# A change to a kernel

A Trainium2 kernel in raw Bass. Each change is traced through the code before it is run; then its result is given, and at the end why.

## The inputs

From the reference program:

~~~python
D_MODEL = 1024
BATCH = 1
SEQ = 256
DEPTH = 2
DN_ALPHA = (2.0 * DEPTH) ** 0.25
DN_BETA = (8.0 * DEPTH) ** -0.25
LN_EPS = 1e-5
NEG_INF = -1e30
D_FF = 256 * ((8 * D_MODEL // 3 + 255) // 256)
MACARON_WEIGHT = 0.5
CONV_CH = D_MODEL
CONV_WIDTH = 31
SSM_D_INNER = D_MODEL
SSM_HEAD_DIM = 64
SSM_HEADS = SSM_D_INNER // SSM_HEAD_DIM
SSM_GROUPS = 4
SSM_HEADS_PER_GROUP = SSM_HEADS // SSM_GROUPS
SSM_STATE = 128
SSM_CONV_WIDTH = 4
SSM_CHUNK = 256
SSM_CONV_DIM = SSM_D_INNER + 2 * SSM_GROUPS * SSM_STATE
NSA_HEAD_DIM = 64
NSA_HEADS = D_MODEL // NSA_HEAD_DIM
NSA_KV_HEADS = 4
NSA_GQA = NSA_HEADS // NSA_KV_HEADS
CMP_LEN = 32
CMP_STRIDE = 16
CMP_HIDDEN = 2 * NSA_HEAD_DIM
SEL_BLOCK = 64
N_SELECT = 16
WINDOW = 512
Q_BLOCK = 64
FORCED_SCORE = 1e4
ROPE_THETA = 10000.0
N_BRANCH = 3
A_IN = 2 * CONV_CH
B_IN = 2 * SSM_D_INNER + 2 * SSM_GROUPS * SSM_STATE + SSM_HEADS
C_IN = NSA_HEADS * NSA_HEAD_DIM + 6 * NSA_KV_HEADS * NSA_HEAD_DIM + 3 * NSA_HEADS
def setup_inputs(seed=0):
    out = dict(first_inputs(seed))
    for name, value in second_inputs(seed + 1).items():
        if name != "x":
            out[name + "_2"] = value
    return out
def setup_inputs(seed=0):
    import zlib
    import numpy as np
    out = dict(_drawn_inputs(seed))
    spreads = {}
    factors = {'ada_b': 8.0,
     'conv_a_b': 8.0,
     'norm_a_g': 8.0,
     'norm_a_b': 8.0,
     'ssm_conv_b': 8.0,
     'ssm_a_log': 2.668,
     'ssm_d': 6.433,
     'ssm_norm_w': 8.0,
     'cmp_pe_k': 8.0,
     'cmp_pe_v': 8.0,
     'cmp_k_w1': 8.0,
     'cmp_k_w2': 8.0,
     'cmp_v_w1': 4.925,
     'cmp_v_w2': 4.173,
     'norm_mix_2': 3.054,
     'att_q_norm_2': 8.0,
     'att_k_norm_2': 8.0,
     'att_sinks_2': 61.792,
     'm_head_norm_2': 7.019}
    for name, (base, spread) in spreads.items():
        noise = np.random.default_rng([zlib.crc32(name.encode()), seed]).standard_normal(out[name].shape)
        drawn = base * np.exp(spread * noise) if base else spread * noise
        out[name] = __import__('jax').numpy.asarray(drawn.astype(out[name].dtype))
    for name, factor in factors.items():
        out[name] = (out[name] * factor).astype(out[name].dtype)
    return out
~~~

## The kernel

This version passes the check below. Parts that the changes do not touch are left out, as marked.

~~~python
from contextlib import ExitStack
import numpy as np
import concourse.bass as bass
from concourse import mybir
F32 = mybir.dt.float32
F32R = mybir.dt.float32r
BF16 = mybir.dt.bfloat16
ALU = mybir.AluOpType
ACT = mybir.ActivationFunctionType
AX = mybir.AxisListType.X
P = 128
S = 256
D = 1024
ND = D // P
DEPTH = 2
RING = 9
# ... lines 17 to 20 left out
NF2 = FF2 // P
# ... lines 22 to 57 left out
E_GATE = 19
E_BR = E_GATE + 16
E_OUT = E_BR + 8
E_FFN = E_OUT + 8
N2 = E_FFN + 2 * NF2
# ... lines 63 to 84 left out
MIX2 = E_BR
def offsets(parts):
    at, out = 0, {}
# ... lines 88 to 96 left out
CON = offsets([("ident", 128), ("mean", 128), ("ones", 128), ("neg", 128), ("tri", 384), ("eps", 1), ("eps2", 1),
# ... lines 98 to 101 left out
def constants():
    f = np.float32
    p = np.arange(P)
    con = np.zeros((P, CON["all"]), f)
    def put(a, off, name, v):
        a[:, off[name]:off[name] + v.shape[1]] = v
    put(con, CON, "ident", np.eye(P, dtype=f))
    put(con, CON, "mean", np.full((P, P), 1.0 / D, f))
    put(con, CON, "ones", np.ones((P, P), f))
    put(con, CON, "neg", np.where(p[None, :] > p[:, None], NEG, 0.0))
    tri = (p[:, None] <= p[None, :]).astype(f)
# ... lines 113 to 119 stand in the diff
    for m in range(P):
        d = m % 64
        rot[m + 32 if d < 32 else m - 32, m] = -1.0 if d < 32 else 1.0
    dup = np.zeros((2, P, P), f)
    for par in range(2):
        for m in range(P):
            dup[par, par * 64 + m % 64, m] = 1.0
    put(con1, CON1, "rot", rot)
    put(con1, CON1, "dup", np.concatenate([dup[0], dup[1]], 1))
    put(con1, CON1, "rdup", np.concatenate([rot @ dup[0], rot @ dup[1]], 1))
    half = 32
# ... lines 131 to 139 left out
    put(con2, CON2, "blk", np.kron(np.eye(2), np.full((64, 64), 1.0 / 64)))
# ... lines 141 to 160 left out
class Modulation:
    def __init__(self, sem):
        self.landed = [sem(f"ada_landed{k}") for k in range(ND)]
        self.used, self.summed, self.columns = sem("ada_used"), sem("ada_summed"), sem("ada_columns")
        self.rows, self.mixed = sem("ada_rows"), sem("ada_mixed")
    def group(self, l, stage, it=0):
        return l * 9 + 2 + 3 * stage + it
    def summed_group(self, l, q, it):
        return l * 6 + 2 + 3 * q + it
class Stream:
    def __init__(self, per_layer, landed, done, base=0):
        self.n, self.landed, self.done, self.base = per_layer, landed, done, base
    def first(self, l):
        return self.base + l * self.n
    def slot(self, l, i):
        return (self.first(l) + i) % RING
    def landed_value(self, l, i, rounds=0):
# ... lines 178 to 183 stand in the diff
    sq=40, var=5, sd=5, sg=8, glu=8, copied=23, aconv=8, xconv=16, xsilu=16, kpe=2, rotp=12, rope=12,
    gelu=1, kc1=1, kcr=1, kc2=1, kcmp=1, vb=1, vbc=1, anrs=8, anorm=8, pv=8, outsg=3, gcopy=24, outm=24, dtexp=1, dtv=1,
    dtt=1, dttc=1, acs=1, acsc=1, xt=4, xdt=4, cb=4, cbm=4, bc=16, ee=16, arg=16, mm=16, yh=16, ysil=8, bnorm=8,
    cs=2, csr=2, cmx=2, cex=2, cp=2, ct=2, ptc=2, sc=16, nmx=16, ex=16, pr=16, tr=16, ptt=16, oc=4, vtt=2)
# ... lines 188 to 194 stand in the diff
    return (DEPTH * SIGNALS1[name] if name in SHARED else 0) + l * SIGNALS2[name] + k
class Buffers:
    pass
def memory(nc, ctx):
    def sb(name, n, dt=F32):
        return ctx.enter_context(nc.sbuf_tensor(name, [P, n], dt))
    def typed_twice(name, n):
        with nc.sbuf_tensor(name, [P, n], F32) as whole:
            pass
        return whole, sb(name + "_parts", n, F32R)
    m = Buffers()
    def tiles(a, n):
# ... lines 207 to 213 left out
    m.h, m.uhi = tiles(h[:], ND), tiles(hparts[:], ND)
    u, ulo = typed_twice("u", ND * S)
    m.u, m.ulo = tiles(u[:], ND), tiles(ulo[:], ND)
# ... lines 217 to 232 left out
    kv, kvr = typed_twice("kv", 2048)
# ... lines 234 to 241 left out
    m.con = sb("con", CON["all"])
    m.con_of = lambda name, n=P, at=0: m.con[:, CON[name] + at:CON[name] + at + n]
# ... lines 244 to 257 left out
    m.uhi_ffn = tiles(acr[:], ND)
    m.sq = tiles(eb[:], ND)
    m.silu = tiles(pt[:, 0:768], 3)
    slots = lambda a, places: [a[:, at:at + S] for at in places]
    HID, HIDHI = (768, 1024, 1360), (1664, 1920, 2256)
    m.hid, m.hidlo, m.hidhi = slots(pt, HID), slots(ptr, HID), slots(ptr, HIDHI)
    m.apad = tiles(ap_[:], ND)
    m.merged = tiles(ap_[:, 0:ND * S], ND)
    m.oT_hi, m.oT_lo = tiles(xp_parts[:, 0:2048], ND), tiles(qr_parts[:], ND)
    m.merged_hi, m.merged_lo = tiles(xp_parts[:, 2048:4096], ND), tiles(xc_parts[:, 0:2048], ND)
    m.ac = tiles(ac[:], ND)
    m.oT = m.ac
    m.xpad = tiles(xp[:], NXB)
    m.xdt = xp[:, 0:2048].rearrange("p (a f) -> p a f", a=2)
    m.yb = tiles(xp[:, 2048:4096], ND)
    m.xc = tiles(xc[:], NXB)
    m.pcmp = cmp_[:, 0:1024].rearrange("p (a h n) -> p a h n", a=2, h=16)
    m.ptc = cmp_[:, 1024:2048].rearrange("p (g t) -> p g t", g=4)
    m.z = tiles(z[:], ND)
# ... lines 277 to 292 left out
    m.nmx = small[:, 436:444].rearrange("p (b r) -> p b r", b=2)
# ... lines 294 to 307 left out
    m.gate2 = tiles(xp[:, 0:4096], 16)
# ... lines 309 to 316 left out
    m.ptt = pt[:].rearrange("p (b k r q) -> p b k r q", b=4, k=2, r=4)
# ... lines 318 to 330 left out
    m.ow = kv[0:4, 0:2048].rearrange("p (k t) -> p k t", k=8)
# ... lines 332 to 340 left out
    m.ps = ctx.enter_context(nc.psum_tensor("ps", [P, 8, 512], F32))
    return m
def chunk_of(m, i):
    at = ((m.first + i) % RING) * 1024
# ... lines 345 to 348 left out
    at = ((m.first + i) % HIGH) * 1024
    return m.high[:, at:at + 1024]
def low_of(m, i):
    at = ((m.first + i) % RING) * 1024
    return m.low[:, at:at + 1024]
def product3(mm, out, m, i, k, xh, xl, start, stop, cols=(0, P), **kw):
    a, b = k * P + cols[0], k * P + cols[1]
    hi, lo = high_of(m, i)[:, a:b], low_of(m, i)[:, a:b]
    mm(out, hi, xh, start=start, stop=False, **kw)
    mm(out, hi, xl, start=False, stop=False, **kw)
    return mm(out, lo, xh, start=False, stop=stop, **kw)
# ... lines 360 to 370 left out
def two(ps, bank, a=0, n=256):
    return ps[:, bank, a:a + 2 * n].rearrange("p (n t) -> p n t", n=2)
def stream_weights(sp, m, source, stream):
# ... lines 374 to 378 left out
    whole = DEPTH * stream.n // RING
# ... lines 380 to 390 left out
        last = mm(m.ps[:, 7, j:j + 1], m.ada_acc[:, j * P:(j + 1) * P], m.con_of("ones", 1), start=True, stop=True)
# ... lines 392 to 401 left out
        last = nc.tensor.transpose(m.ps[:, 3, a * P:(a + 1) * P], m.ada_rows[:, a * P:(a + 1) * P], m.con_of("ident"))
    return last
def tensor1(nc, t, m, sem, stream, ada):
    ps, con = m.ps, m.con_of
    landed, done = stream.landed, stream.done
    mm = nc.tensor.matmul
    def layer(l):
        m.first = stream.first(l)
        at = lambda name, k: l * SIGNALS1[name] + k
        landed_at = lambda i, rounds=0: stream.landed_value(l, i, rounds)
        done_at = lambda i, rounds=0: stream.done_value(l, i, rounds)
# ... lines 413 to 434 left out
        def ffn(q, cb):
# ... lines 436 to 439 left out
            def up(i, f, fk):
                for c in range(2):
                    t.wait_ge(sem["lo"], at("lo", 2 * NF * q + 2 * fk + c + 1))
# ... lines 443 to 446 left out
            def up_first(i):
                t.wait_ge(sem["lo"], at("lo", 2 * NF * q + 2))
                ends = pair_by_tiles(t, mm, m, [ps[:, 4 + 2 * c, c * S:(c + 1) * S] for c in range(2)], (i, i + 1),
                                     m.uhi_ffn, m.ulo, lambda k: t.wait_ge(sem["uhi"], at("uhi", 28 * q + k + 1)),
                                     lambda k: t.wait_ge(sem["ulo"], at("ulo", 28 * q + k + 1)))
                ends[0].then_inc(done, 1)
                ends[1].then_inc(done, 1)
            def down(i, f, fk, last=False):
                t.wait_ge(sem["lo_g"], at("lo_g", q * (NF + FRONT) + fk + 1))
                t.wait_ge(sem["hidlo"], at("hidlo", q * NF + fk + 1))
# ... lines 457 to 478 left out
        for n in range(8):
# ... lines 480 to 483 left out
            if n == 0:
                low_made(C_GLU + 1)
                ends = pair_by_tiles(t, mm, m, [ps[:, unit(3 * c), c * S:(c + 1) * S] for c in range(2)], (C_GLU, C_GLU + 1),
                                     m.uhi, m.ulo, lambda k: t.wait_ge(sem["uhi"], at("uhi", 8 + k + 1)),
                                     lambda k: t.wait_ge(sem["ulo"], at("ulo", 8 + k + 1)))
# ... lines 489 to 493 left out
            if n == 2:
                t.wait_ge(ada.rows, l + 1)
# ... lines 496 to 538 left out
        def project_gate_a(n):
# ... lines 540 to 544 left out
            elif n >= 2:
                t.wait_ge(sem["gcopy"], at("gcopy", n - 1))
# ... lines 547 to 554 left out
        def project_a(n):
            if n == 0:
                t.wait_ge(sem["gcopy"], at("gcopy", 8))
# ... lines 558 to 651 left out
        for a in range(2):
            t.wait_ge(sem["xdt"], at("xdt", 2 * a + 2))
            for h in range(16):
                lo = 64 * (h % 2)
# ... lines 656 to 660 left out
        t.wait_ge(sem["outm"], at("outm", 3))
# ... lines 662 to 677 left out
        for h in range(16):
# ... lines 679 to 683 left out
            if h < 15:
                if r == 0:
                    if g == 0:
                        t.wait_ge(sem["csr"], at("csr", 2))
                    else:
                        t.wait_ge(sem["outm"], at("outm", 4 + g))
                elif r == 1:
                    t.wait_ge(sem["cbm"], at("cbm", g + 1))
                elif r == 2:
                    if g == 0:
                        t.wait_ge(sem["arg"], at("arg", 1))
                    else:
                        t.wait_ge(sem["gcopy"], at("gcopy", 8 + 2 * g))
                else:
                    t.wait_ge(sem["gcopy"], at("gcopy", 9 + 2 * g))
# ... lines 699 to 715 left out
            if h == 15:
                for k in range(2):
                    if k == 0:
                        t.wait_ge(sem["gcopy"], at("gcopy", 15))
# ... lines 720 to 730 left out
        def scores(i):
            g, a, b = i // 4, (i // 2) % 2, i % 2
            kl = P * (a + 1)
            if i >= 2:
                t.wait_ge(sem["ex"], at("ex", i - 1))
            for r in range(4):
                h = 4 * g + r
                lo = 64 * (h % 2)
                last = mm(score_view(ps, i, a)[:, place_of(r)], m.qr[lo:lo + 64, h // 2, a * P:(a + 1) * P],
                          m.kr[lo:lo + 64, b, g, 0:kl], start=True, stop=True)
            last.then_inc(sem["sc"], 1)
        def turn(i):
            a = (i // 2) % 2
            t.wait_ge(sem["pr"], at("pr", i + 1))
            if i >= 1:
                t.wait_ge(sem["ptt"], at("ptt", i))
# ... lines 747 to 750 left out
            last.then_inc(sem["tr"], 1)
        def values(i2):
            g, a = i2 // 2, i2 % 2
            o = ps[:, 0, :].rearrange("p (i t) -> p i t", i=2)
            if a == 0:
                if g >= 1:
                    t.wait_ge(sem["oc"], at("oc", g))
                for i in range(2):
                    mm(o[:, i], m.vb[:, g, i], m.ptc[:, g], start=i == 0, stop=False, skip_group_check=True)
            t.wait_ge(sem["ptt"], at("ptt", 2 * i2 + 2))
            for b in range(2):
                for k in range(a + 1):
                    for par in range(2):
                        last = mm(o[64 * par:64 * par + 64, :, a * P:(a + 1) * P],
                                  m.vt[:, b, k, g * 64:(g + 1) * 64],
                                  m.ptt[:, (2 * i2 + b) % 4, k, 2 * par:2 * par + 2], start=False, stop=a == 1 and b == 1 and k == 1,
                                  skip_group_check=True)
            last.then_inc(sem["pv"], 1)
# ... lines 769 to 778 left out
        def split_output(i, out, xh, xl, ready):
            t.wait_ge(sem["lo_m"], at("lo_m", mix1(i) - FRONT + 1))
            for k in range(ND):
                if ready is not None:
                    t.wait_ge(sem["ulo"], at("ulo", ready(k)))
# ... lines 784 to 788 left out
        t.wait_ge(sem["outm"], at("outm", 8))
        t.wait_ge(sem["gcopy"], at("gcopy", 16))
# ... lines 791 to 797 left out
        for i in range(16):
            if i + 2 < 16:
                scores(i + 2)
            if i == 0:
                t.wait_ge(sem["gcopy"], at("gcopy", 17))
                gate_product(2, 1)
                t.wait_ge(sem["ysil"], at("ysil", 8))
                t.wait_ge(sem["gcopy"], at("gcopy", 18))
            elif i % 2 == 0 and i <= 10:
                t.wait_ge(sem["outm"], at("outm", 8 + i // 2))
                gate_product(2 + i // 2, 1)
            elif i % 2 == 1:
                if i <= 11:
                    t.wait_ge(sem["gcopy"], at("gcopy", 19 + i // 2))
                else:
                    t.wait_ge(sem["outm"], at("outm", 8 + i // 2))
# ... lines 814 to 816 left out
            if i == 14:
                t.wait_ge(sem["ex"], at("ex", 15))
                t.wait_ge(sem["oc"], at("oc", 3))
# ... lines 820 to 825 left out
        t.wait_ge(sem["ex"], at("ex", 16))
# ... lines 827 to 829 left out
        t.wait_ge(sem["oc"], at("oc", 4))
# ... lines 831 to 833 left out
        for n in range(4, 8):
            t.wait_ge(sem["outm"], at("outm", 13 + n))
            split_output(C_PC + n, ps[:, unit(j), 0:S], m.oT_hi, m.oT_lo, (lambda k: 16 + k // 2 + 1) if n == 4 else None)
            j += 1
        for n in range(8):
            if n < 4:
                t.wait_ge(sem["outm"], at("outm", 21 + n))
# ... lines 841 to 856 left out
def scalar1(nc, a, m, sem, stream, ada, par_source, aside, con_source, con_b, next_hi):
    ps, con = m.ps, m.con_of
    landed, done = stream.landed, stream.done
    act = nc.scalar.activation
    def layer(l):
        m.first = stream.first(l)
        at = lambda name, k: l * SIGNALS1[name] + k
        landed_at = lambda i, rounds=0: stream.landed_value(l, i, rounds)
        done_at = lambda i, rounds=0: stream.done_value(l, i, rounds)
        par = lambda name, at=0, n=1: m.par[:, PAR1[name] + at:PAR1[name] + at + n]
        bank = lambda j: 4 + j % 4
        def high(i, rounds=0):
            made = next_hi if i >= N1 and l == DEPTH - 1 else sem["hi"]
            act(high_of(m, i), chunk_of(m, i), ACT.Copy).then_inc(made, 1)
# ... lines 871 to 879 left out
        def whole_h(i):
            for n in range(ND):
                a.wait_ge(sem["whole"], at("whole", 8 * i + n + 1))
                last = act(m.h[:, n], m.h[:, n], ACT.Identity, bias=m.entry[:, 32 * i + 24 + n:32 * i + 25 + n])
            last.then_inc(sem["based"], 1)
        def later_high(i, rounds=0):
            a.wait_ge(landed[stream.slot(l, i)], landed_at(i, rounds))
            a.wait_ge(done, done_at(i - HIGH, rounds))
# ... lines 888 to 894 left out
                a.wait_ge(sem["hid"], at("hid", q * NF + fk + 1))
                act(m.hidhi[f % 3], m.hid[f % 3], ACT.Copy).then_inc(sem["hidhi"], 1)
# ... lines 897 to 1012 left out
            act(m.gate_a[:, n], ps[:, 2 + n % 2, 0:S], ACT.Copy).then_inc(sem["gcopy"], 1)
# ... lines 1014 to 1036 left out
        act(m.gate_a[:], m.gate_a[:], ACT.Sigmoid).then_inc(sem["outsg"], 1)
# ... lines 1038 to 1068 left out
                    ACT.Copy).then_inc(sem["gcopy"], 1)
# ... lines 1070 to 1083 left out
        last.then_inc(sem["outsg"], 1)
        a.wait_ge(sem["var"], at("var", 3))
        act(m.sd, ps[:, 0, 0:S], ACT.Sqrt, bias=con("eps", 1)).then_inc(sem["sd"], 1)
        def exps(i):
            k = (i // 2) % 2
            a.wait_ge(sem["nmx"], at("nmx", i + 1))
            if i >= 2:
                a.wait_ge(sem["tr"], at("tr", i - 1))
            for r in range(4):
                last = act(m.e[:, i % 2, r, 0:P * (k + 1)], score_view(ps, i, k)[:, r], ACT.Exp,
                           bias=m.nmx[:, i % 2, r:r + 1], accum_out=m.sums[:, i % 2, r:r + 1])
            last.then_inc(sem["ex"], 1)
        def turned(i):
            k = (i // 2) % 2
            a.wait_ge(sem["tr"], at("tr", i + 1))
            if i >= 4:
                a.wait_ge(sem["pv"], at("pv", (i - 4) // 2 + 1))
            act(m.ptt[:, i % 4, 0:k + 1].rearrange("p k r q -> p k (r q)"), ps[:, 2:3 + k, :], ACT.Copy)\
                .then_inc(sem["ptt"], 1)
        def heads_out(g):
            a.wait_ge(sem["pv"], at("pv", 2 * g + 2))
            act(m.oT_hi[:, 2 * g:2 * g + 2], two(ps, 0), ACT.Copy).then_inc(sem["uhi"], 1)
            act(m.oT[:, 2 * g:2 * g + 2], two(ps, 0), ACT.Copy).then_inc(sem["oc"], 1)
        def merged_high(n):
            a.wait_ge(sem["outm"], at("outm", 16 + n + 1))
# ... lines 1109 to 1111 left out
            act(m.gate_c[:, n], ps[:, bank_, 0:S], ACT.Copy).then_inc(sem["gcopy"], 1)
# ... lines 1113 to 1133 left out
        act(m.gate_c[:], m.gate_c[:], ACT.Sigmoid).then_inc(sem["outsg"], 1)
# ... lines 1135 to 1160 left out
        last = nc.vector.tensor_scalar(m.ada_acc, m.ada[k], c, None, ALU.mult)
    else:
        last = nc.vector.scalar_tensor_tensor(m.ada_acc, m.ada[k], c, m.ada_acc, ALU.mult, ALU.add)
# ... lines 1164 to 1174 left out
def affine(nc, v, m, i, g, b):
    tt, ts = nc.vector.tensor_tensor, nc.vector.tensor_scalar
# ... lines 1177 to 1187 left out
def vector1(nc, v, m, sem, stream, ada, squared):
    ps, con = m.ps, m.con_of
    landed, done = stream.landed, stream.done
    tt, ts, stt = nc.vector.tensor_tensor, nc.vector.tensor_scalar, nc.vector.scalar_tensor_tensor
    def layer(l):
        m.first = stream.first(l)
        at = lambda name, k: l * SIGNALS1[name] + k
        landed_at = lambda i, rounds=0: stream.landed_value(l, i, rounds)
        done_at = lambda i, rounds=0: stream.done_value(l, i, rounds)
        par = lambda name, at=0, n=1: m.par[:, PAR1[name] + at:PAR1[name] + at + n]
        c1 = lambda name, n=P, at=0: m.conb[:, CON1[name] + at:CON1[name] + at + n]
        bank = lambda j: 4 + j % 4
# ... lines 1200 to 1202 left out
            tt(low_of(m, i), chunk_of(m, i), high_of(m, i), ALU.subtract).then_inc(sem["lo"], 1)
# ... lines 1204 to 1220 left out
                .then_inc(sem["ulo"], 1)
# ... lines 1222 to 1224 left out
                    .then_inc(sem["whole"], 1)
# ... lines 1226 to 1231 left out
        def centre(k, src, bank_, k0, dst=None):
# ... lines 1233 to 1239 left out
        def norm(at, bank_, dst=None):
# ... lines 1241 to 1247 left out
        def ffn(q, cb, keep, next_low):
# ... lines 1249 to 1254 left out
                tt(m.hid[f % 3], ps[:, b, S:2 * S], m.silu[:, f % 3], ALU.mult).then_inc(sem["hid"], 1)
            def hidden_low(f, fk):
                v.wait_ge(sem["hidhi"], at("hidhi", q * NF + fk + 1))
                tt(m.hidlo[f % 3], m.hid[f % 3], m.hidhi[f % 3], ALU.subtract)\
                    .then_inc(sem["hidlo"], 1)
# ... lines 1260 to 1285 left out
            def ready(n):
                if n in (0, 2, 4):
                    v.wait_ge(sem["pairs"], at("pairs", 3 * q + n // 2 + 1))
                elif n == 6:
                    v.wait_ge(done, done_at(cb + 65))
# ... lines 1291 to 1368 left out
        def tap(n, k):
# ... lines 1370 to 1375 left out
            else:
                stt(m.ac[:, n], x, w, sums, ALU.mult, ALU.add).then_inc(sem["aconv"], 1)
# ... lines 1378 to 1419 left out
        ts(m.dtw[:, 4], m.dtw[:, 3], m.aexp[0:16], -1.0, ALU.mult, ALU.mult).then_inc(sem["dtv"], 1)
# ... lines 1421 to 1436 left out
        def add_branch(branch, n, y, chunk):
            g = (m.gate_b, m.gate_c)[branch - 1][:, n]
            if n == 0:
                v.wait_ge(sem["outsg"], at("outsg", 1 + branch))
            v.wait_ge(done, done_at(chunk))
            tt(g, y, g, ALU.mult)
            v.drain()
            tt(m.merged[:, n], m.merged[:, n], g, ALU.add).then_inc(sem["outm"], 1)
        def first_branch(n, chunk, b):
            v.wait_ge(done, done_at(chunk))
            tt(m.merged[:, n], ps[:, b, 0:S], m.gate_a[:, n], ALU.mult).then_inc(sem["outm"], 1)
        v.wait_ge(sem["dtt"], at("dtt", 1))
        nc.vector.tensor_copy(m.dtt, ps[:, bank(j), 0:64]).then_inc(sem["dttc"], 1)
        v.wait_ge(sem["outsg"], at("outsg", 1))
        v.wait_ge(done, done_at(C_PA))
# ... lines 1452 to 1554 left out
        def maxima(i):
            a = (i // 2) % 2
            v.wait_ge(sem["sc"], at("sc", i + 1))
# ... lines 1558 to 1561 left out
            nc.vector.tensor_reduce(m.nmx[:, i % 2], s, AX, ALU.max, negate=True).then_inc(sem["nmx"], 1)
        def weights(i):
            g, a, b = i // 4, (i // 2) % 2, i % 2
            f = m.fac[:, i % 2]
            v.wait_ge(sem["ex"], at("ex", i + 1))
# ... lines 1567 to 1575 left out
            last.then_inc(sem["pr"], 1)
        def heads_low(g):
            v.wait_ge(sem["oc"], at("oc", g + 1))
            pair = slice(2 * g, 2 * g + 2)
            tt(m.oT_lo[:, pair], m.oT[:, pair], m.oT_hi[:, pair], ALU.subtract).then_inc(sem["ulo"], 1)
        def merged_low(n):
            v.wait_ge(sem["uhi"], at("uhi", 20 + n + 1))
            tt(m.merged_lo[:, n], m.merged[:, n], m.merged_hi[:, n], ALU.subtract).then_inc(sem["ulo"], 1)
# ... lines 1584 to 1586 left out
        for n in range(ND):
            stt(m.yb[:, n], m.yb[:, n], par("nw", n), m.rs, ALU.mult, ALU.mult).then_inc(sem["bnorm"], 1)
# ... lines 1589 to 1620 left out
        residual(8, 1, lambda n: ps[:, bank(8 + n), 0:S], lambda n: v.wait_ge(done, done_at(C_WO + n)), lows)
# ... lines 1622 to 1636 left out
    for n in range(ND):
        stt(m.h[:, n], m.h[:, n], m.ln_last[:, n:n + 1], m.rs_h[:], ALU.mult, ALU.mult).then_inc(sem["whole"], 1)
# ... lines 1639 to 1655 left out
        at = lambda name, k: l * SIGNALS1[name] + k
# ... lines 1657 to 1710 left out
def log1p(nc, v, y, z, z2, out, p):
    tt, ts, stt = nc.vector.tensor_tensor, nc.vector.tensor_scalar, nc.vector.scalar_tensor_tensor
# ... lines 1713 to 1729 left out
def tensor2(nc, t, m, sem, stream, pairs, con_b):
    ps, con = m.ps, m.con_of
    landed, done = stream.landed, stream.done
    mm = nc.tensor.matmul
    def layer(l):
        m.first = stream.first(l)
        at = lambda name, k: at2(l, name, k)
        landed_at = lambda i, rounds=0: stream.landed_value(l, i, rounds)
        done_at = lambda i, rounds=0: stream.done_value(l, i, rounds)
# ... lines 1739 to 1753 left out
        def pair(i, j):
# ... lines 1755 to 1758 left out
        ends = pair_by_tiles(t, mm, m, [ps[:, unit(3 * c), c * S:(c + 1) * S] for c in range(2)], (E_Q, E_Q + 1),
                             m.uhi2, m.ulo, lambda k: t.wait_ge(sem["uhi"], at("uhi", k + 1)),
                             lambda k: t.wait_ge(sem["ulo"], at("ulo", k + 1)))
# ... lines 1762 to 1799 left out
        for n in range(3, 5):
            t.wait_ge(sem["hsd"], at("hsd", n - 2))
            j = spread(n, j)
        t.wait_ge(sem["hsd"], at("hsd", 3))
# ... lines 1804 to 1806 left out
        t.wait_ge(sem["hsd"], at("hsd", 4))
# ... lines 1808 to 1813 left out
        for n in range(5):
            if n == 0:
                t.wait_ge(sem["hsd"], at("hsd", 5))
# ... lines 1817 to 1836 left out
        def scores(i):
            g, a = i // 2, i % 2
            if i >= 2:
                t.wait_ge(sem["ex"], at("ex", i - 1))
            for r in range(4):
                lo = 64 * (r % 2)
                last = mm(score_view(ps, i, a)[:, place_of(r)], m.qa[lo:lo + 64, 2 * g + r // 2, a * P:(a + 1) * P],
                          m.ka[lo:lo + 64, g, 0:P * (a + 1)], start=True, stop=True)
            last.then_inc(sem["sc"], 1)
        def turn(i):
            t.wait_ge(sem["pr"], at("pr", i + 1))
            if i >= 1:
                t.wait_ge(sem["ptt"], at("ptt", i))
# ... lines 1850 to 1853 left out
            last.then_inc(sem["tr"], 1)
        def values(i):
            g, a = i // 2, i % 2
            o = ps[:, g, :].rearrange("p (i t) -> p i t", i=2)
            t.wait_ge(sem["ptt"], at("ptt", i + 1))
            for k in range(a + 1):
                for q in range(2):
                    last = mm(o[64 * q:64 * q + 64, :, a * P:(a + 1) * P], m.va[:, k, g * 64:(g + 1) * 64],
                              m.ptt[:, i, k, 2 * q:2 * q + 2], start=a == 0, stop=a == 1 and k == 1,
                              skip_group_check=True)
            last.then_inc(sem["pv"], 1)
        def gates_beside(k, bank):
            t.wait_ge(sem["gcopy"], at("gcopy", k - 1 if k < 4 else k))
# ... lines 1867 to 1878 left out
        t.wait_ge(sem["gcopy"], at("gcopy", 3))
# ... lines 1880 to 1885 left out
        t.wait_ge(sem["gcopy"], at("gcopy", 6))
        values(2)
        def head_row(h):
            return m.con[0:4, CON["ident"] + h:CON["ident"] + h + 1].to_broadcast([4, P])
        def scale_side(h):
            lo = 64 * (h % 2)
            if h < 2:
                t.wait_ge(sem["ex"], at("ex", 3 + h))
            else:
                t.wait_ge(sem["qkm"], at("qkm", h - 1))
            q, k = m.qm[lo:lo + 64, h // 2], m.km[lo:lo + 64, h // 2]
# ... lines 1897 to 1900 left out
            mm(ps[:, unit(2 * h + 1), 0:S], head_row(h), m.ow[:, 5], start=True, stop=True).then_inc(sem["bc"], 1)
# ... lines 1902 to 1920 left out
        def spread_factors():
            t.wait_ge(sem["rows"], at("rows", 2))
            for h in range(4):
                last = mm(ps[:, 1 + h // 2, (h % 2) * S:(h % 2 + 1) * S], head_row(h), m.ow[:, 1], start=True, stop=True)
                if h % 2 == 1:
                    last.then_inc(sem["bc"], 1)
        def branch(k4):
# ... lines 1928 to 1932 left out
            else:
                t.wait_ge(sem["outm"], at("outm", k4 - 3))
            t.wait_ge(sem["lo"], at("lo", k4 + 1))
            xh, xl = ((m.att_hi, m.att_lo), (m.hm_hi, m.hm_lo))[b]
            for c in range(2):
                for k in range(4):
                    if q == 0 and c == 0 and k % 2 == 0:
                        t.wait_ge(sem["ulo"], at("ulo", 8 + 2 * b + k // 2 + 1))
                    last = product3(mm, ps[:, unit(k4), c * S:(c + 1) * S], m, E_BR + k4, 4 * c + k, xh[:, k], xl[:, k],
# ... lines 1942 to 1946 left out
        t.wait_ge(sem["ptt"], at("ptt", 4))
        gate_pair(6, 2)
        t.wait_ge(sem["oc"], at("oc", 2))
# ... lines 1950 to 1954 left out
        t.wait_ge(sem["gcopy"], at("gcopy", 8))
        head_out(2)
        branch(0)
        head_out(3)
        denominators()
        branch(1)
        square_sums()
        branch(2)
        spread_factors()
        for k4 in range(3, 8):
            branch(k4)
# ... lines 1966 to 1979 stand in the diff
        for b in range(4):
            mm(ps[:, b, :], m.zero[:, 0:P], m.zero[:], start=True, stop=False, skip_group_check=True)
        def up(i, f, fk):
            t.wait_ge(sem["lo"], at("lo", 16 + fk + 1))
            for k in range(ND):
                last = product3(mm, ps[:, 4 + f % 3, 0:S], m, i, k, m.uhi_ffn[:, k], m.ulo[:, k],
                                start=k == 0, stop=k == ND - 1)
            last.then_inc(done, 1)
        def down(i, f, fk, last=False):
            t.wait_ge(sem["lo_g"], at("lo_g", MIX2 + fk + 1))
            t.wait_ge(sem["hidlo"], at("hidlo", fk + 1))
            for n in range(ND):
                x = product3(mm, ps[:, n // 2, (n % 2) * S:(n % 2 + 1) * S], m, i, n, m.hidhi[f % 3],
                             m.hidlo[f % 3], start=False, stop=last, skip_group_check=True)
# ... lines 1994 to 1996 left out
        t.wait_ge(sem["lo"], at("lo", 18))
        ends = pair_by_tiles(t, mm, m, [ps[:, 4 + c, 0:S] for c in range(2)], (E_FFN, E_FFN + 1), m.uhi_ffn, m.ulo,
                             lambda k: t.wait_ge(sem["uhi"], at("uhi", 16 + k + 1)),
                             lambda k: t.wait_ge(sem["ulo"], at("ulo", 16 + k + 1)))
# ... lines 2001 to 2007 left out
        for f in range(29, NF2):
# ... lines 2009 to 2013 left out
def scalar2(nc, a, m, sem, stream, whole):
    ps, con = m.ps, m.con_of
    landed, done = stream.landed, stream.done
    act = nc.scalar.activation
    def layer(l):
        m.first = stream.first(l)
        at = lambda name, k: at2(l, name, k)
        landed_at = lambda i, rounds=0: stream.landed_value(l, i, rounds)
        done_at = lambda i, rounds=0: stream.done_value(l, i, rounds)
        par = lambda name, at=0, n=1: m.par2[:, l * PAR2["all"] + PAR2[name] + at:l * PAR2["all"] + PAR2[name] + at + n]
        bank = lambda j: 4 + j % 4
        def high(i):
            act(high_of(m, i), chunk_of(m, i), ACT.Copy).then_inc(sem["hi"], 1)
        def later_high(i, rounds=0):
            a.wait_ge(landed[stream.slot(l, i)], landed_at(i, rounds))
            a.wait_ge(done, done_at(i - HIGH, rounds))
            high(i)
        def rms():
            for n in range(ND):
                if l == 0:
                    a.wait_ge(whole, DEPTH * SIGNALS1["whole"] + n + 1)
                    act(m.sq[:, n], m.h[:, n], ACT.Square, bias=m.ln_last[:, 8 + n:9 + n]).then_inc(sem["usq"], 1)
                    continue
                if n % 2 == 0:
                    a.wait_ge(sem["xres"], at("xres", n // 2 - 3))
                act(m.sq[:, n], m.h[:, n], ACT.Square).then_inc(sem["usq"], 1)
            a.wait_ge(sem["uvar"], at("uvar", 1))
            act(m.sd, ps[:, 0, 0:S], ACT.Sqrt, bias=con("eps2", 1)).then_inc(sem["usd"], 1)
        def high_u(i, dst):
            for n in range(ND):
                a.wait_ge(sem["umod"], at("umod", 8 * i + n + 1))
                act(dst[:, n], m.u[:, n], ACT.Copy).then_inc(sem["uhi"], 1)
# ... lines 2046 to 2049 left out
        def queries(q, first, banks):
            if len(banks) == 2:
                later_high(first + 3)
            a.wait_ge(done, done_at(first + len(banks) - 1))
            for c, b in enumerate(banks):
                src = ps[:, b, c * S:(c + 1) * S]
                act(m.qk_raw[q + c], src, ACT.Copy)
# ... lines 2057 to 2060 left out
        a.wait_ge(done, done_at(E_IF))
        act(m.ow[:, 0], ps[0:4, bank(1), 0:S], ACT.Identity, bias=par("ib")[0:4])
        act(m.ow[:, 1], ps[32:36, bank(1), 0:S], ACT.Identity, bias=par("fb")[32:36]).then_inc(copied, 1)
        later_high(E_IF + 3)
        a.drain()
        act(m.ow[:, 2], m.ow[:, 1], ACT.Abs)
        a.drain()
        act(m.ow[:, 3], m.ow[:, 2], ACT.Exp, scale=-1.0).then_inc(sem["fexp"], 1)
# ... lines 2069 to 2071 left out
        a.wait_ge(done, done_at(E_V))
        act(m.va_t, ps[:, bank(j), 0:S], ACT.Copy).then_inc(copied, 1)
        later_high(E_V + 3)
        j += 1
        def value_copy(q, j):
            later_high(E_VM + 2 * q + 3)
            a.wait_ge(done, done_at(E_VM + 2 * q + 1))
            act(m.vm_t[:, q], two(ps, bank(j)), ACT.Copy).then_inc(copied, 1)
            later_high(E_VM + 2 * q + 4)
        def root(n, j):
            a.wait_ge(sem["hvar"], at("hvar", n + 1))
            act(m.hsq[n], ps[:, bank(j), 0:S], ACT.Sqrt, bias=con("eps2", 1)).then_inc(sem["hsd"], 1)
        def pair_copy(i, dst, b):
            later_high(i + 3)
            a.wait_ge(done, done_at(i + 1))
            act(dst, two(ps, b), ACT.Copy).then_inc(copied, 1)
# ... lines 2088 to 2096 left out
        def output_gate(q, b):
            later_high(E_OM + 2 * q + 3)
            a.wait_ge(done, done_at(E_OM + 2 * q + 1))
            act(m.om[:, 2 * q:2 * q + 2], two(ps, b), ACT.Sigmoid).then_inc(copied, 1)
            later_high(E_OM + 2 * q + 4)
        output_gate(0, bank(14))
        a.wait_ge(sem["vtt"], at("vtt", 1))
        act(m.va, two(ps, 0, 0, P), ACT.Copy)
        for q in range(2):
            last = act(m.vm[:, :, q * S:(q + 1) * S], two(ps, 2 + q), ACT.Copy)
        last.then_inc(sem["vtc"], 1)
        output_gate(1, 1)
        def gate_copy(k, bank_):
# ... lines 2110 to 2116 stand in the diff
        a.wait_ge(sem["dup"], at("dup", 1))
        act(m.ka, two(ps, bank(20)), ACT.Copy).then_inc(sem["dupc"], 1)
        def exps(i):
            a.wait_ge(sem["nmx"], at("nmx", i + 1))
            if i >= 2:
                a.wait_ge(sem["tr"], at("tr", i - 1))
            for r in range(4):
                act(m.e[:, i % 2, r, 0:P * (i % 2 + 1)], score_view(ps, i, i % 2)[:, r], ACT.Exp,
                    bias=m.nmx[:, i % 2, r:r + 1], accum_out=m.sums[:, i % 2, r:r + 1])
            act(m.esink[:, i % 2], m.esink[:, i % 2], ACT.Exp).then_inc(sem["ex"], 1)
        def turned(i):
            a.wait_ge(sem["tr"], at("tr", i + 1))
            k = i % 2
            act(m.ptt[:, i, 0:k + 1].rearrange("p k r q -> p k (r q)"), ps[:, 2:3 + k, :], ACT.Copy)\
                .then_inc(sem["ptt"], 1)
        def heads_out(g):
            a.wait_ge(sem["pv"], at("pv", 2 * g + 2))
            act(m.att_hi[:, 2 * g:2 * g + 2], two(ps, g), ACT.Copy).then_inc(sem["uhi"], 1)
            act(m.att[:, 2 * g:2 * g + 2], two(ps, g), ACT.Copy).then_inc(sem["oc"], 1)
# ... lines 2136 to 2154 left out
        for h in range(4):
            if h == 0:
                a.wait_ge(sem["mt"], at("mt", 1))
                act(m.ow[:, 4], m.ow[:, 6], ACT.Exp)
# ... lines 2159 to 2162 left out
            elif h < 3:
                gate_copy(5 + h, 1 + h)
            if h >= 1:
                square_head(h - 1)
            if h == 1:
                later_high(E_BR)
            elif h == 2:
                later_high(E_BR + 1)
                later_high(E_BR + 2)
        square_head(3)
        later_high(E_BR + 3)
# ... lines 2174 to 2182 stand in the diff
        later_high(E_BR + 5)
        for q in range(2):
            pair_high("hm", q, m.hm_hi[:, 2 * q:2 * q + 2], m.hm[:, 2 * q:2 * q + 2])
        later_high(E_BR + 6)
        later_high(E_BR + 7)
        for q in range(4):
            pair_high("outm", 4 + q, m.uhi_ffn[:, 2 * q:2 * q + 2], m.merged[:, 2 * q:2 * q + 2])
            if q < 2:
                later_high(E_OUT + q)
        for i in range(2, 8):
            later_high(E_OUT + i)
        for q in range(4):
            if 1 <= q < 3:
                later_high(E_FFN + q - 1)
            a.wait_ge(sem["xres"], at("xres", q + 1))
# ... lines 2198 to 2200 left out
        act(m.sd, ps[:, 0, 0:S], ACT.Sqrt, bias=con("eps2", 1)).then_inc(sem["usd"], 1)
        later_high(E_FFN + 2)
        high_u(1, m.uhi_ffn)
        def relu(i, f, rounds=0):
            a.wait_ge(done, done_at(i, rounds))
            act(m.silu[:, f % 3], ps[:, 4 + f % 3, 0:S], ACT.Relu).then_inc(sem["relu"], 1)
        def hidden_high(f, fk):
            a.wait_ge(sem["hid"], at("hid", fk + 1))
            act(m.hidhi[f % 3], m.hid[f % 3], ACT.Copy).then_inc(sem["hidhi"], 1)
        def step(i, f, fk, rounds=0):
            relu(i, f, rounds)
# ... lines 2212 to 2214 left out
        relu(E_FFN, 0)
# ... lines 2216 to 2222 left out
        relu(E_FFN + 61, 31)
# ... lines 2224 to 2229 left out
def vector2(nc, v, m, sem, stream, pairs, con_b):
    ps, con = m.ps, m.con_of
    landed, done = stream.landed, stream.done
    tt, ts, stt = nc.vector.tensor_tensor, nc.vector.tensor_scalar, nc.vector.scalar_tensor_tensor
    def layer(l):
        m.first = stream.first(l)
        at = lambda name, k: at2(l, name, k)
        landed_at = lambda i, rounds=0: stream.landed_value(l, i, rounds)
        done_at = lambda i, rounds=0: stream.done_value(l, i, rounds)
        par = lambda name, at=0, n=1: m.par2[:, l * PAR2["all"] + PAR2[name] + at:l * PAR2["all"] + PAR2[name] + at + n]
        c2 = lambda name, n=P, at=0: m.conb[:, CON2[name] + at:CON2[name] + at + n]
        bank = lambda j: 4 + j % 4
        def rms(k, gain, uhi):
            v.wait_ge(sem["usd"], at("usd", k + 1))
            nc.vector.reciprocal(m.rs, m.sd)
            v.drain()
            for n in range(ND):
                stt(m.u[:, n], m.h[:, n], par(gain, n), m.rs, ALU.mult, ALU.mult).then_inc(sem["umod"], 1)
# ... lines 2248 to 2250 left out
        def low_u(k, n, uhi):
            v.wait_ge(sem["uhi"], at("uhi", 16 * k + n + 1))
            tt(m.ulo[:, n], m.u[:, n], uhi[:, n], ALU.subtract).then_inc(sem["ulo"], 1)
        rms(0, "nmix", m.uhi2)
        w = lambda k: m.ow[:, k]
        v.wait_ge(sem["fexp"], at("fexp", 1))
        log1p(nc, v, w(3), w(2), w(4), w(5), w(6))
        ts(w(1), w(1), 0.0, None, ALU.min)
# ... lines 2259 to 2270 left out
        for n in range(5):
            v.wait_ge(sem["hsd"], at("hsd", n + 1))
            nc.vector.reciprocal(m.hsq[n], m.hsq[n])
            v.drain()
            stt(m.qk_raw[n], m.qk_raw[n], par("qn" if n < 4 else "kn"), m.hsq[n], ALU.mult, ALU.mult)\
# ... lines 2276 to 2290 left out
        def maxima(i):
            g, a = i // 2, i % 2
            mx, sink = m.mx[:, i % 2], par("sink", 4 * g, 4)
            v.wait_ge(sem["sc"], at("sc", i + 1))
# ... lines 2295 to 2304 left out
            ts(m.nmx[:, i % 2], mx, -1.0, None, ALU.mult)
            tt(m.esink[:, i % 2], sink, mx, ALU.subtract)
            v.drain()
            v.nop().then_inc(sem["nmx"], 1)
        def weights(i):
            f = m.fac[:, i % 2]
            v.wait_ge(sem["ex"], at("ex", i + 1))
            tt(f, m.sums[:, i % 2], m.esink[:, i % 2], ALU.add)
            v.drain()
            nc.vector.reciprocal(f, f)
            v.drain()
            for r in range(4):
                p = m.e[:, i % 2, r, 0:P * (i % 2 + 1)]
                last = ts(p, p, f[:, r:r + 1], None, ALU.mult)
            last.then_inc(sem["pr"], 1)
# ... lines 2320 to 2325 left out
        def scaled(h):
            v.wait_ge(sem["hsq"], at("hsq", h + 1))
            stt(m.hm[:, h], ps[:, h, 0:S], par("hn", h), m.om[:, h], ALU.mult, ALU.mult).then_inc(sem["scaled"], 1)
        def low_out(i):
            v.wait_ge(sem["hi"], at("hi", i + 1))
            tt(low_of(m, i), chunk_of(m, i), high_of(m, i), ALU.subtract).then_inc(sem["lo"], 1)
        def pair_low(k, dst, src, hi):
            v.wait_ge(sem["uhi"], at("uhi", 8 + k + 1))
            tt(dst, src, hi, ALU.subtract).then_inc(sem["ulo"], 1)
        def att_low(g):
            v.wait_ge(sem["oc"], at("oc", g + 1))
            pair = slice(2 * g, 2 * g + 2)
            pair_low(g, m.att_lo[:, pair], m.att[:, pair], m.att_hi[:, pair])
        for h in range(4):
# ... lines 2340 to 2343 left out
            ts(m.ee[:, h % 2, 0:S], ps[:, b, 0:S], m.rt[:, 0, h:h + 1], 0.0, ALU.add, ALU.min)
            ts(m.ee[:, h % 2, S:S + P], ps[:, b, P:S], m.rt[:, 1, h:h + 1], 0.0, ALU.add, ALU.min)\
                .then_inc(sem["arg"], 1)
            v.drain()
            v.wait_ge(sem["ee"], at("ee", h + 1))
            tt(m.mm2[:, h], m.ee[:, h % 2], m.qkm[:, h % 2], ALU.mult).then_inc(sem["mm"], 1)
            if h >= 1:
                scaled(h - 1)
            if h == 1:
                att_low(0)
                att_low(1)
                low_out(E_BR)
            elif h == 2:
# ... lines 2357 to 2408 stand in the diff
            tt(low_of(m, i), chunk_of(m, i), high_of(m, i), ALU.subtract).then_inc(sem["lo"], 1)
        for q in range(4):
            if q < 2:
                low_out(E_OUT + 3 + 2 * q)
                low_out(E_OUT + 4 + 2 * q)
            elif q == 2:
                low_out(E_OUT + 7)
            else:
# ... lines 2417 to 2423 stand in the diff
        def hidden(f, fk):
            v.wait_ge(sem["relu"], at("relu", fk + 1))
            tt(m.hid[f % 3], m.silu[:, f % 3], m.silu[:, f % 3], ALU.mult).then_inc(sem["hid"], 1)
        def hidden_low(f, fk):
            v.wait_ge(sem["hidhi"], at("hidhi", fk + 1))
            tt(m.hidlo[f % 3], m.hid[f % 3], m.hidhi[f % 3], ALU.subtract)\
                .then_inc(sem["hidlo"], 1)
        def step(f, fk):
            hidden(f, fk)
            hidden_low(f, fk)
            if not isinstance(fk, int) or fk < 30:
# ... lines 2435 to 2439 left out
        for f in range(28, NF2):
            step(f, f)
        for q in range(4):
            if q < 3:
                v.wait_ge(pairs, DEPTH * SIGNALS1["pairs"] + 3 * l + q + 1)
            else:
                v.wait_ge(done, done_at(E_FFN + 63))
            tt(m.h[:, 2 * q:2 * q + 2], two(ps, q), m.h[:, 2 * q:2 * q + 2], ALU.add).then_inc(sem["xres"], 1)
# ... lines 2448 to 2452 left out
        at = lambda name, k: at2(l, name, k)
# ... lines 2454 to 2470 left out
def build(nc, x, c, con, con1, con2, stream1, ada_w, stream2, par1, par2, aside, out):
    with ExitStack() as ctx:
        m = memory(nc, ctx)
        sem = lambda name: ctx.enter_context(nc.semaphore(name))
        sem1 = {name: sem("a_" + name) for name in SIGNALS1}
        first = Stream(N1, [sem(f"landed{s}") for s in range(RING)], sem("done"))
# ... lines 2477 to 2482 left out
        def _(sp):
# ... lines 2484 to 2491 left out
            for q in range(4):
                sp.wait_ge(sem2["xres"], (DEPTH - 1) * SIGNALS2["xres"] + 5 + q)
# ... lines 2494 to 2503 left out
        def _(a):
# ... lines 2505 to 2507 left out
            scalar2(nc, a, m, sem2, second, sem1["whole"])
# ... lines 2509 to 2571 left out
        def put(name, v):
            p[0:v.shape[0], PAR1[name]:PAR1[name] + v.shape[1]] = v
# ... lines 2574 to 2619 left out
        def put(name, v):
            p[0:v.shape[0], PAR2[name]:PAR2[name] + v.shape[1]] = v
# ... lines 2622 to 2637 left out
    con, con1, con2 = constants()
# ... lines 2639 to 2653 left out
~~~

## The check

Each version is built for the chip and then run in the instruction-level simulator with its race detector on. The run must end, and the outputs must be finite and agree with the reference within bounds. A version can fail by a data race, a semaphore race, a deadlock, NaN or inf, wrong values, a read of memory that it has not written, or a refusal by the build. The simulator fills memory that was never written with NaN and refuses most reads of bytes that still belong to an earlier tile.

## Change 1, to the kernel above

~~~diff
--- before.py
+++ after.py
@@ -113,7 +113,7 @@
     tri3 = np.concatenate([tri, np.ones((P, P), f), tri], 1)
     put(con, CON, "tri", tri3)
     put(con, CON, "eps", np.full((P, 1), 1e-5, f))
-    put(con, CON, "eps2", np.full((P, 1), 1e-6, f))
+    put(con, CON, "eps2", np.full((P, 1), EPS2, f))
     put(con, CON, "valid", (p[:, None] >= 31).astype(f))
     con1 = np.zeros((P, CON1["all"]), f)
     rot = np.zeros((P, P), f)
@@ -178,6 +178,7 @@
         return 16 * ((self.first(l) + i) // RING + 1 + rounds)
     def done_value(self, l, i, rounds=0):
         return self.first(l) + i + 1 + RING + rounds * RING
+EPS2 = 1e-6
 SIGNALS1 = dict(
     layer_done=1, par=16, umod=24, uhi=36, ulo=36, hi=6 * NF + MIX1, lo=4 * NF, lo_m=MIX1 - FRONT, lo_g=2 * NF + FRONT,
     aside=16, back=16, whole=24, based=3, pairs=6, silu=2 * NF, hid=2 * NF, hidhi=2 * NF, hidlo=2 * NF, resid=24, mu=4, cent=32,
@@ -188,7 +189,7 @@
 SIGNALS2 = dict(
     usq=16, uvar=2, usd=2, copied=11, hsq=4, hvar=7, hsd=6, qn=5, rotp=5, rope=5, dup=1,
     dupc=1, fexp=1, mt=1, rt=1, mtc=1, qk=4, qkm=4, bc=6, rows=2, arg=4, ee=4, mm=4, num=4, absd=1, scaled=4, hm=2,
-    sc=4, nmx=4, ex=4, pr=4, tr=4, ptt=4, pv=4, oc=2, gcopy=8, outsg=1, outm=8, relu=NF2, hid=NF2, hidhi=NF2, hidlo=NF2, xres=8,
+    sc=4, nmx=4, ex=4, pr=4, tr=4, ptt=4, pv=4, oc=2, gcopy=8, outm=8, relu=NF2, hid=NF2, hidhi=NF2, hidlo=NF2, xres=8,
     umod=16, uhi=24, ulo=24, hi=2 * NF2 + E_FFN, lo=NF2 + E_FFN - E_BR, lo_g=NF2 + MIX2, vtt=1, vtc=1)
 SHARED = ("umod", "uhi", "ulo", "copied", "arg", "ee", "mm", "sc", "ex", "pr", "vtt")
 def at2(l, name, k):
@@ -1966,14 +1967,24 @@
         j = 8
         for q in range(4):
             t.wait_ge(sem["outm"], at("outm", 5 + q))
-            for c in range(2):
-                t.wait_ge(sem["lo"], at("lo", 8 + 2 * q + c + 1))
-                for k in range(ND):
+            def out_part(c, tiles, whole):
+                for k in tiles:
                     if q == 0 and c == 0 and k % 2 == 0:
                         t.wait_ge(sem["ulo"], at("ulo", 12 + k // 2 + 1))
                     last = product3(mm, ps[:, unit(j), c * S:(c + 1) * S], m, E_OUT + 2 * q + c, k, m.uhi_ffn[:, k], m.ulo[:, k],
-                                    start=k == 0, stop=k == ND - 1)
-                last.then_inc(done, 1)
+                                    start=k == 0 and (whole or c == 0), stop=k == ND - 1, skip_group_check=not whole)
+                return last
+            if q == 0:
+                for tiles in (range(4), range(4, 6), range(6, ND)):
+                    for c in range(2):
+                        t.wait_ge(sem["lo"], at("lo", 8 + c + 1))
+                        last = out_part(c, tiles, False)
+                        if tiles[-1] == ND - 1:
+                            last.then_inc(done, 1)
+            else:
+                for c in range(2):
+                    t.wait_ge(sem["lo"], at("lo", 8 + 2 * q + c + 1))
+                    out_part(c, range(ND), True).then_inc(done, 1)
             j += 1
         rms(1)
         t.wait_ge(sem["usd"], at("usd", 2))
@@ -2110,7 +2121,7 @@
             if k < 7 and k != 1:
                 later_high(E_GATE + 2 * k + 3)
             a.wait_ge(done, done_at(E_GATE + 2 * k + 1))
-            act(m.gate2[:, 2 * k:2 * k + 2], two(ps, bank_), ACT.Copy).then_inc(sem["gcopy"], 1)
+            act(m.gate2[:, 2 * k:2 * k + 2], two(ps, bank_), ACT.Tanh, scale=0.5).then_inc(sem["gcopy"], 1)
             if k < 6:
                 later_high(E_GATE + 2 * k + 4)
         gate_copy(0, 0)
@@ -2174,9 +2185,8 @@
         a.wait_ge(sem["hvar"], at("hvar", 6))
         act(m.ow[:, 0], ps[0:4, 0, 0:S], ACT.Abs).then_inc(sem["absd"], 1)
         later_high(E_BR + 4)
-        act(m.gate2[:], m.gate2[:], ACT.Sigmoid).then_inc(sem["outsg"], 1)
         a.wait_ge(sem["rows"], at("rows", 1))
-        act(m.ow[:, 1], m.ow[:, 1], ACT.Sqrt, bias=m.con[0:4, CON["eps2"]:CON["eps2"] + 1]).then_inc(sem["hsd"], 1)
+        act(m.ow[:, 1], m.ow[:, 1], ACT.Sqrt).then_inc(sem["hsd"], 1)
         def pair_high(signal, k, dst, src):
             a.wait_ge(sem[signal], at(signal, k + 1))
             act(dst, src, ACT.Copy).then_inc(sem["uhi"], 1)
@@ -2357,52 +2367,51 @@
                 low_out(E_BR + 1)
         low_out(E_BR + 2)
         scaled(3)
-        recip, factor = m.ow[:, 0], m.ow[:, 1]
+        def gated(b, q):
+            v.wait_ge(done, done_at(E_BR + 4 * b + q))
+            y, g, out = two(ps, bank(12 + 4 * b + q)), m.gate2[:, 8 * b + 2 * q:8 * b + 2 * q + 2], m.merged[:, 2 * q:2 * q + 2]
+            if b == 0:
+                last = stt(out, g, 1.0, y, ALU.add, ALU.mult)
+            else:
+                stt(g, g, 1.0, y, ALU.add, ALU.mult)
+                v.drain()
+                last = tt(out, out, g, ALU.add)
+            last.then_inc(sem["outm"], 1)
+        v.wait_ge(sem["gcopy"], at("gcopy", 8))
+        gated(0, 0)
+        floor, factor = m.ow[:, 0], m.ow[:, 1]
         v.wait_ge(sem["absd"], at("absd", 1))
-        tt(recip, recip, m.ow[:, 4], ALU.max)
+        stt(floor, floor, 1e-15, m.ow[:, 4], ALU.max, ALU.max)
         v.drain()
-        nc.vector.reciprocal(recip, recip)
+        ts(floor, floor, 1e18, EPS2 ** 0.5, ALU.min, ALU.mult)
         v.drain()
+        tt(floor, floor, floor, ALU.mult)
         low_out(E_BR + 3)
+        v.drain()
         v.wait_ge(sem["hvar"], at("hvar", 7))
-        stt(factor, ps[0:4, 3, S:2 * S], 1.0 / P, recip, ALU.mult, ALU.mult)
-        v.drain()
-        tt(factor, factor, recip, ALU.mult).then_inc(sem["rows"], 1)
+        stt(factor, ps[0:4, 3, S:2 * S], 1.0 / P, floor, ALU.mult, ALU.add).then_inc(sem["rows"], 1)
+        gated(0, 1)
         v.wait_ge(sem["hsd"], at("hsd", 6))
-        nc.vector.reciprocal(factor, factor)
-        v.drain()
-        tt(factor, factor, recip, ALU.mult).then_inc(sem["rows"], 1)
+        nc.vector.reciprocal(factor, factor).then_inc(sem["rows"], 1)
+        low_out(E_BR + 4)
         for q in range(2):
             v.wait_ge(sem["bc"], at("bc", 5 + q))
             pair = m.hm[:, 2 * q:2 * q + 2]
             tt(pair, pair, two(ps, 1 + q), ALU.mult).then_inc(sem["hm"], 1)
-        low_out(E_BR + 4)
+        gated(0, 2)
         for q in range(2):
             pair = slice(2 * q, 2 * q + 2)
             pair_low(2 + q, m.hm_lo[:, pair], m.hm[:, pair], m.hm_hi[:, pair])
-        j = 12
-        for b in range(2):
-            for q in range(4):
-                if b == 0 and q == 0:
-                    v.wait_ge(sem["outsg"], at("outsg", 1))
-                v.wait_ge(done, done_at(E_BR + 4 * b + q))
-                y, g, out = two(ps, bank(j)), m.gate2[:, 8 * b + 2 * q:8 * b + 2 * q + 2], m.merged[:, 2 * q:2 * q + 2]
-                if b == 0:
-                    last = tt(out, y, g, ALU.mult)
-                else:
-                    tt(g, y, g, ALU.mult)
-                    v.drain()
-                    last = tt(out, out, g, ALU.add)
-                last.then_inc(sem["outm"], 1)
-                if b == 0:
-                    if q in (0, 2):
-                        low_out(E_BR + 5 + q // 2)
-                else:
-                    if q < 3:
-                        low_out(E_BR + 7 + q)
-                    pair = slice(2 * q, 2 * q + 2)
-                    pair_low(4 + q, m.ulo[:, pair], m.merged[:, pair], m.uhi_ffn[:, pair])
-                j += 1
+        low_out(E_BR + 5)
+        gated(0, 3)
+        low_out(E_BR + 6)
+        for q in range(4):
+            gated(1, q)
+            pair = slice(2 * q, 2 * q + 2)
+            if q < 3:
+                low_out(E_BR + 7 + q)
+            pair_low(4 + q, m.ulo[:, pair], m.merged[:, pair], m.uhi_ffn[:, pair])
+        j = 20
         low_out(E_OUT + 2)
         def low(i, count):
             v.wait_ge(sem["hi"], at("hi", E_FFN + count))
@@ -2417,7 +2426,7 @@
                 low(E_FFN, 1)
                 low(E_FFN + 1, 2)
             v.wait_ge(done, done_at(E_OUT + 2 * q + 1))
-            tt(m.h[:, 2 * q:2 * q + 2], two(ps, bank(j)), m.h[:, 2 * q:2 * q + 2], ALU.add)\
+            stt(m.h[:, 2 * q:2 * q + 2], two(ps, bank(j)), 0.5, m.h[:, 2 * q:2 * q + 2], ALU.mult, ALU.add)\
                 .then_inc(sem["xres"], 1)
             j += 1
         rms(1, "nffn", m.uhi_ffn)
~~~

### Trace

1. The hunks in order.
   - `EPS2` becomes a module name with value 1e-6 and fills the `eps2` constant.
   - `outsg` leaves `SIGNALS2`.
   - The first output pair (q=0) is issued in tile chunks 0-3, 4-5, 6-7, alternating the two halves of one PSUM bank.
   - `gate_copy` applies `ACT.Tanh, scale=0.5` into `m.gate2`.
   - Scalar loses the Sigmoid, and the row Sqrt loses its bias.
   - Vector gets `gated(b, q)`, interleaved with new row arithmetic on `m.ow[:, 0]` and `m.ow[:, 1]`, and `low_out` calls move.
   - The residual add gains a factor 0.5.

2. Names. `constants()` reads `EPS2` only when called, after the module has loaded, so its later position is harmless. The printed second-part uses of `outsg` are the Scalar increment and the Vector wait, and both are removed. Part one keeps its own `outsg`. `for tiles in (...)` binds a local of `layer`; the helper `tiles` belongs to `memory`.

3. Gate algebra. Old: y·sigmoid(g). New: (tanh(g/2)+1)·y, which is 2·y·sigmoid(g). Both branches carry the factor 2, so `m.merged`, its high part and its low part are doubled. The output product is linear, and `two(ps, bank(j)), 0.5, m.h..., ALU.mult, ALU.add` halves it. `gate_copy` covers all eight pairs k=0..7, so no tile keeps an ungated value.

4. Row algebra. Old: r/sqrt(ms·r²+eps), with r=1/max(|n|, ow4). That equals 1/sqrt(ms+eps/r²). New: `floor` = max(|n|, 1e-15, ow4), capped at 1e18, times 1e-3, squared, then ms added. Sqrt and reciprocal give the same factor. The smallest square is (1e-18)²=1e-36, a normal fp32; the largest is 1e30. Sqrt never sees zero. The cap differs only for a denominator beyond 1e18, and nothing printed suggests that.

5. Are the row dependencies fenced? stt, `v.drain()`, ts, `v.drain()`, tt, `low_out(E_BR + 3)`, `v.drain()`, then the stt reading `floor`. All are fenced. That stt increments `rows` to 1; Scalar waits 1, takes the root in place and increments `hsd` to 6. Vector waits 6, and the reciprocal raises `rows` to 2, which `spread_factors` waits for. Totals of 2 rows and 6 hsd match the dictionary. The Trainium skill's VectorE page warns that a same-engine read after write needs more than queue order; the drains stand wherever a result is consumed at once.

6. Operands. `stt(out, g, 1.0, y, ...)` has g in SBUF and y in PSUM, both [128,2,256]. The factor stt has one PSUM input, and so does the residual. The Trainium skill's PSUM page allows at most one PSUM tensor input for a VectorE instruction, so each is legal. PSUM is not written by any of them.

7. Is `gate2` complete when `gated(0, 0)` runs? Vector waits `gcopy` 8. Scalar makes that copy at h=2 (`gate_copy(5 + h, 1 + h)`, k=7), before `square_head(3)`. `scaled(3)` already waits `hsq` 4, so the new wait adds no cycle.

8. Can `gated(0, 0)` deadlock on `done_at(E_BR)`? Tensor issues head_out(2), branch(0), head_out(3), denominators. The old Vector program stood at `absd`, which comes from Tensor work behind branch(0), so branch(0) never needed anything Vector does after `scaled(3)`. Its low weights and att lows are made at h=1. It closes.

9. The middle calls. `gated(0, 1)` needs branch(1), which lies before `square_sums`, whose `hvar` 7 was already waited. `gated(0, 2)` needs branch(2), before `spread_factors`, whose `bc` 5 and 6 were waited. `gated(0, 3)` needs branch(3), which waits `lo` 4, supplied by `low_out(E_BR + 3)`. All are satisfied in order.

10. Scalar's supply of high parts. HIGH is in a left-out line; the gate code `later_high(E_GATE + 2 * k + 3)` ahead of the done wait suggests 3. Then high E_BR+4 needs done E_BR+1 and precedes the wait on `rows` 1, so `low_out(E_BR + 4)` is fed. E_BR+5 needs branch(2), E_BR+6 branch(3), E_BR+7 branch(4). Branch(4) needs `outm` 1, `lo` 5 and the hm lows: all come before `gated(1, 0)`. After it, `low_out(E_BR + 7)` finds its high ready, and `pair_low(4)` needs `uhi` 13, which follows `outm` 5. For q=1 the same pattern uses E_OUT and `uhi` 14; for q=2, E_OUT+1 and 15; q=3 has `uhi` 16 and no low_out. `low_out(E_OUT + 2)` needs branch(7), finished before `gated(1, 3)`.

11. Counts. `lo` is incremented for E_BR+0,1,2,3,4,5,6,7, E_OUT, E_OUT+1, E_OUT+2 in that order. `outm` is four for b=0, then four for b=1. `ulo` keeps att, hm, merged. The thresholds Tensor uses still name the same items.

12. Banks. `bank(12 + 4b + q)` gives 4..7 for both branches. Branch(4+q) overwrites after `outm` q+1, raised by `gated(0, q)` after its read. Output q waits `outm` 5+q. Vector's `j = 20` starts at bank 4, the same as the old j after eight steps from 12.

13. Output q=0. c=0,k=0 has start=True and clears the whole bank's bits in the touched quadrants. c=1,k=0 has start=False at columns 256-511, whose bits are clear, so it overwrites. Later chunks add, and no second start wipes c=0's partial; the Trainium skill's PSUM page describes exactly this use of one `first_mm` with disjoint columns. For q=1..3 each c is contiguous and may start for itself, since c=0 is finished by then.

14. Its waits. c=0 takes ulo 13,14 in the first chunk, 15 in the second, 16 in the third; c=1 follows with the same k. `lo` 10 comes from `low_out(E_OUT + 1)`, issued before pair_low(6), with no dependence on output done. The two done increments occur only in chunk `range(6, ND)`, c=0 then c=1: E_OUT, then E_OUT+1. Vector reads after the second.

15. Earlier writes of `m.merged` (in `ap_`). Could those bytes still hold `hm`, or `mm2` read by denominators? `gated(0, 0)` can run before denominators finishes, and three gated calls precede the last reads of `hm`. The placements of `mm2` and `hm` are in left-out lines. Printed `merged` and `gate2` lie in `ap_` and `xp`, and `ow` in `kv`, so these are disjoint. Nothing printed shows an overlap.

16. Remaining same-engine order. `gated(1, q)` drains between writing g and reading it; its `out` was written at least one drain earlier (q=3 has the drain of `gated(1, 0)` between). `pair_low` reads merged after `uhi`, which follows `outm`.

17. Weighing: no printed line yields a fault. The riskiest access is the early write of `m.merged[:, 0:2]`, whose aliasing is unseen; the riskiest visible one is the interleaved accumulation, closed by `start=k == 0 and (whole or c == 0)`. The forecast is a pass, with aliasing races as the leftover risk.

Verdict before the run: it passes the check (chance of passing: 82 in 100).

### Result

The version passed the check. It also gave the right result on a Trainium2 chip.

## Why change 1 passed

A near version failed with a data race:

~~~text
RaceCondition: Single-core race (core 0)
READ(kv) without proper synchronization with prior op WRITE(kv) which is DVE instruction #2420, but this READ is only synchronized with DVE instructions through #2419.
Prior Instruction I-23057 : DVE TensorTensor out=[dt.float32@kv_set:[[2048, 4], [1, 256]]] in=[dt.float32@kv_set:[[2048, 4], [1, 256]], dt.float32@kv_set:[[2048, 4], [1, 256]]] op=AluOpType.mult 
[cut]
~~~

From that version to this one:

~~~diff
--- before.py
+++ after.py
@@ -2388,4 +2388,5 @@
         tt(floor, floor, floor, ALU.mult)
         low_out(E_BR + 3)
+        v.drain()
         v.wait_ge(sem["hvar"], at("hvar", 7))
         stt(factor, ps[0:4, 3, S:2 * S], 1.0 / P, floor, ALU.mult, ALU.add).then_inc(sem["rows"], 1)
~~~

The easiest place to break is the new row chain on `m.ow[:, 0]`, which is `floor`. `tt(floor, floor, floor, ALU.mult)` writes it, `low_out(E_BR + 3)` follows, and `stt(factor, ps[0:4, 3, S:2 * S], 1.0 / P, floor, ...)` reads it. `m.ow` is a view of `kv[0:4, 0:2048]`.

The `v.drain()` after `low_out(E_BR + 3)` orders write and read. The near version lacks only that line. Its message names DVE TensorTensor #2420, a multiply with output and both inputs on 4 partitions of 256 elements in `kv_set`, which fits the squaring. The read is ordered only through #2419. The reader is cut from the message, but is likely the factor `stt`. The waits on `hi` and `hvar` come from work on other engines and do not wait for the square.

The message decides the rule: Vector queue order and an intervening `low_out` do not count as ordering. The Trainium skill's VectorE page agrees that the DRAIN which follows every op by itself (not an explicit `v.drain()`) does not make a same-engine read after write safe, but reports that one intervening DVE op removed the measured stale reads. There message and page differ, so harm on a chip from the near version is unclear (not run there).

Elsewhere, the split q=0 output keeps its sums through `start=k == 0 and (whole or c == 0)`.

The trace in hindsight. Step 5 decided it: it placed the `v.drain()` between the square of `floor` and its reader, exactly the line the near version lacks. Recounted: `ulo` 13 to 16, `lo` 9 and 10, `outm` 5+q, banks 4 to 7 and `j = 20` all agree with the code. Step 10 rested on a guessed HIGH of 3, and step 15 left the placement of `hm` and `mm2` open because those lines are left out. The passing check reports no race or deadlock from either in the simulator, and the chip run gave the right result.

To carry over. When a Vector row calculation is rewritten in place with other Vector work between its steps, check for a drain or semaphore wait between each write and its next read; here the checker did not accept the intervening `low_out` as one.
